# A change to a kernel

A Trainium2 kernel in raw Bass. Each change is traced through the code before it is run; then its result is given, and at the end why.

## The inputs

From the reference program:

~~~python
D_MODEL = 1024
BATCH = 1
SEQ = 256
DEPTH = 2
HEAD_DIM = 64
N_MIX_HEADS = D_MODEL // HEAD_DIM
CONV_WIDTH = D_MODEL // 4
CONV_GROUPS = CONV_WIDTH // HEAD_DIM
RET_HEADS = (N_MIX_HEADS - CONV_GROUPS) // 2
MOBA_HEADS = N_MIX_HEADS - CONV_GROUPS - RET_HEADS
RET_WIDTH = RET_HEADS * HEAD_DIM
MOBA_WIDTH = MOBA_HEADS * HEAD_DIM
IN_COLS = 4 * RET_WIDTH + 3 * MOBA_WIDTH + 3 * CONV_WIDTH
CONV_K = 3
RET_CHUNK = 128
MOBA_BLOCK = 256
MOBA_TOPK = 3
MOBA_Q_CHUNK = 16
REL_BUCKETS = 32
REL_MAX_DIST = 128
ROPE_BASE = 10000.0
D_FF = 256 * ((8 * D_MODEL // 3 + 255) // 256)
DN_ALPHA = (2.0 * DEPTH) ** 0.25
DN_BETA = (8.0 * DEPTH) ** -0.25
LN_EPS = 1e-5
F32 = jnp.float32
CTX_LEN = 256
GRID_W = 64
N_Q_HEADS = 8
N_KV_HEADS = 2
GQA_GROUP = N_Q_HEADS // N_KV_HEADS
Q_WIDTH = N_Q_HEADS * HEAD_DIM
KV_WIDTH = N_KV_HEADS * HEAD_DIM
CONV_WIDTH_2 = D_MODEL - Q_WIDTH
CONV_KERNEL = 31
IN_COLS_2 = Q_WIDTH + 2 * KV_WIDTH + 2 * CONV_WIDTH_2
Q_BLOCK = 128
def setup_inputs(seed=0):
    out = dict(first_inputs(seed))
    for name, value in second_inputs(seed + 1).items():
        if name != "x":
            out[name + "_2"] = value
    return out
def setup_inputs(seed=0):
    import zlib
    import numpy as np
    out = dict(_drawn_inputs(seed))
    spreads = {}
    factors = {'rel_bias': 3.522,
     'q_gain_2': 8.0,
     'k_gain_2': 8.0,
     'conv_b_2': 3.861,
     'ln_g_2': 4.602,
     'ln_b_2': 5.14,
     'beta_attn_2': 5.265,
     'beta_conv_2': 5.383,
     'final_g_2': 2.825}
    for name, (base, spread) in spreads.items():
        noise = np.random.default_rng([zlib.crc32(name.encode()), seed]).standard_normal(out[name].shape)
        drawn = base * np.exp(spread * noise) if base else spread * noise
        out[name] = __import__('jax').numpy.asarray(drawn.astype(out[name].dtype))
    for name, factor in factors.items():
        out[name] = (out[name] * factor).astype(out[name].dtype)
    return out
~~~

## The kernel

This version passes the check below. Parts that the changes do not touch are left out, as marked.

~~~python
from collections import namedtuple
from contextlib import ExitStack
import concourse.bass as bass
import numpy as np
from concourse import mybir
F32 = mybir.dt.float32
I32 = mybir.dt.int32
U32 = mybir.dt.uint32
ALU = mybir.AluOpType
ACT = mybir.ActivationFunctionType
AX = mybir.AxisListType.X
P = 128
D = 1024
S = 256
TT = S // P
DK = D // P
L = 2
HD = 64
RET_H, MOBA_H = 6, 6
# ... lines 20 to 29 left out
CW2, TAPS2 = 512, 31
# ... lines 31 to 34 left out
EH, EK, TOPK = 8, 128, 16
PICKS = EH * TOPK
# ... lines 37 to 39 left out
RING = 8
BESIDE = RING + TT
# ... lines 42 to 56 left out
ROW_AT, TURNS_TAKEN, LAST_USE = ring_plan(256)
NSCALE = 4
TAP_HEADS = 12
def taps_at(i):
    return range(TAPS2 * i // TAP_HEADS, TAPS2 * (i + 1) // TAP_HEADS)
LEFT = 26
LEFT_FIRST, LEFT_SECOND = 5, 8
FOUND = [(0, 0, 1), (0, 1, 2)] + [(t, 2 * q, 2 * q + 2) for t in range(TT) for q in range(4) if t + q]
UPS = 3
WS = 4
WCOL = 4096
MODS_N, MODP, MODW = 6, 4, D // 4
# ... lines 69 to 77 left out
PER_LAYER = ("inputs_loaded rows_loaded late_rows_loaded stored groups_done dve_step silu_ready gates_loaded stat_ready "
             "root_ready norm_ready xT_ready cols_ready proj_ready conv_in_ready rot_ready qkT_ready max_ready probs_ready "
             "probsT_ready ret_ready conv_ready conv_read pad_ready diag_ready act_in_ready act_out_ready merged_ready "
             "catT_ready mix_read y_scale_ready y_read h_ready picksT_ready keysT_ready score_read up_read conv_done "
             "gelu_done hidden_ready picks_ready rows_used gelu_ready coef_ready weights_spread scaled_rows_used scale_ready "
             "h_copied sums_added down_read").split()
# ... lines 84 to 91 left out
    def of(self, *name):
        return self.at[name]
class Banks:
    def __init__(self, pe, banks):
        self.pe, self.banks, self.i, self.read_out = pe, banks, 0, {}
    def take(self, sem, value):
        b = self.banks[self.i % len(self.banks)]
        self.i += 1
        self.hold(b, sem, value)
# ... lines 101 to 105 left out
        self.banks, self.i = [x for x in self.in_turn() if x != b], 0
    def put_back(self, b):
        self.banks, self.i = [b] + self.in_turn(), 0
    def hold(self, b, sem, value):
        if b in self.read_out:
            self.pe.wait_ge(*self.read_out[b])
        self.read_out[b] = (sem, value)
# ... lines 113 to 126 left out
def program(nc, A, out):
    with ExitStack() as ctx:
        named = {}
        def sem(name):
            return ctx.enter_context(nc.semaphore(name))
        def sbuf(name, shape, dt=F32, at=None):
# ... lines 133 to 135 left out
        mod_stored = [sem(f"mod_stored{i}") for i in range(2)]
        row_landed = [sem(f"row_landed{i}") for i in range(BESIDE)]
        pair_landed = [sem(f"pair_landed{i}") for i in range(PLACES)]
        first_loaded = [sem(f"first_loaded{i}") for i in range(WS)]
# ... lines 140 to 146 stand in the diff
        mod_loaded = [sem(f"mod_loaded{i}") for i in range(3)]
        mod_bias_loaded = sem("mod_bias_loaded")
        keys_loaded = sem("keys_loaded")
        up_loaded = [sem(f"up_loaded{i}") for i in range(UPS)]
        down_loaded = [sem(f"down_loaded{i}") for i in range(2)]
        left_used = sem("left_used")
        beside_used = sem("beside_used")
        ctx_loaded = sem("ctx_loaded")
        tables_loaded = sem("tables_loaded")
        final_loaded = sem("final_loaded")
        final_ready = sem("final_ready")
        out_stored = sem("out_stored")
        def layer_signals(which):
            return Signals(weights_loaded=[sem(f"weights_loaded{i}_{which}") for i in range(WS)],
                           **{name: sem(f"{name}_{which}") for name in PER_LAYER})
        layers = [layer_signals(l) for l in range(L)]
        first_and_last = [(one.weights_loaded[0].num, one[-1].num) for one in layers]
        def clear_layer(pool, l):
            pool.sem_clear(range(first_and_last[l][0], first_and_last[l][1] + 1))
            pool.sem_inc(cleared, 1)
        mod_dram = nc.dram_tensor("mod_dram", (L, 2, 6 * D), F32, kind="Internal").ap()
        rel_dram = nc.dram_tensor("rel_dram", (MOBA_H, 2 * S - 1), F32, kind="Internal")
        bias_dram = nc.dram_tensor("bias_dram", (P, MOBA_H * 3 * P), F32, kind="Internal").ap()
# ... lines 170 to 178 left out
        X = sbuf("X", [P, TT, D])
        W = sbuf("W", [P, WS, WCOL])
        XT = sbuf("XT", [P, DK, S])
        CT = sbuf("CT", [P, DK, S])
        ROWS = sbuf("ROWS", [P, RING, D])
        H = sbuf("H", [P, TT, D])
# ... lines 185 to 187 left out
        WGT = sbuf("WGT", [P, TT, PICKS])
        DOT = sbuf("DOT", [P, TT, PICKS])
        ONE = sbuf("ONE", [1, 32])
        G = sbuf("G", [P, MOBA_H * 3 * P])
        RAW = sbuf("RAW", [3 * FT + 6, P])
        SC = DOT[:].rearrange("p t n -> p (t n)").rearrange("p (k m) -> p k m", k=DK)
        XF = X[:].rearrange("p t d -> p (t d)")
        MODB = XF[0:1, 0:D]
        MODS = XF[:, D:D + 2 * MODW].rearrange("p (i n) -> p i n", i=2)
        COEF = sbuf("COEF", [P, TT, PICKS])
        BASE = sbuf("BASE", [P, 1])
# ... lines 199 to 203 left out
        PS = ctx.enter_context(nc.psum_tensor("PS", [P, 8, 512], F32))
        x_dram = A["x"].rearrange("o (t p) d -> p (o t) d", p=P)
# ... lines 206 to 209 left out
        def wview(name, l, o, n):
            return A[name][:, D * o:D * (o + n)].rearrange("l (p k n) -> l p k n", p=P, k=DK)[l]
# ... lines 212 to 220 left out
        def transposes(pe, s, banks, groups, name, src, n_k, sem_, base, width=P):
# ... lines 222 to 241 left out
        def first_load(sp, c, layer):
            if layer < L:
                name, n = "w_in", 512
                sp.dma_start(wslot(c, DK, n), wview(name, layer, c * 512, n)).then_inc(first_loaded[c], 16)
            else:
                name, o, n = CHUNKS2[c]
                sp.dma_start(wslot(c, DK, n), wview(name, layer - L, o, n)).then_inc(first_loaded[c], 16)
# ... lines 249 to 253 left out
        def small_rows(sp, l):
# ... lines 255 to 259 left out
            for i, name in enumerate(("ln_g_2", "ln_b_2")):
                sp.dma_start(LNR[:, i, :], A[name].rearrange("(o l) n -> l o n", o=1)[l].to_broadcast([P, CW2])).then_inc(gains_loaded, 16)
        def raw_load(sp, l):
            sp.dma_start(RAW[0:3 * FT, :], A["ffn_conv_w"].rearrange("l k (f p) -> l (k f) p", p=P)[l]).then_inc(raw_loaded, 16)
            sp.dma_start(RAW[3 * FT:3 * FT + 6, :], A["conv_w"].rearrange("l k (f p) -> l (k f) p", p=P)[l]).then_inc(raw_loaded, 16)
# ... lines 265 to 286 left out
        def left_in(engine, i):
            slot = left_slot(i)
            beside = (L * 2 * PICKS - LEFT - 1 - slot) // BESIDE + 1
            engine.wait_ge(row_landed[slot], 16 * (beside + (1 if i < RING else 2 + (i - RING) // (RING - 2))))
# ... lines 291 to 325 left out
        def mod_pe(pe, s, banks, groups, g):
# ... lines 327 to 338 left out
            ins.then_inc(s.groups_done, groups.mark("mod", g))
            groups.at["mod", g, "bank"] = b
        def mod_act(act, s, groups, g):
            act.wait_ge(s.groups_done, groups.of("mod", g))
            if g >= 2:
                act.wait_ge(mod_stored[g % 2], 32 * (g // 2))
            nc.scalar.copy(mod_rows_of(g), PS[:, groups.at["mod", g, "bank"], 0:MODW]).then_inc(mod_read, 1)
            act.wait_ge(mod_read, g + 1)
# ... lines 347 to 358 left out
        def stream_buffers(ph, latent):
# ... lines 360 to 379 left out
            AR = ROWS[:].rearrange("p k d -> p (k d)")
# ... lines 381 to 428 left out
        def stream_pe_in(pe, s, banks, groups, B, beside=None, first=0, turned=0):
            for i, (c, t) in enumerate(PROJ2_ORDER):
# ... lines 431 to 438 left out
                matmul_rows(pe, b, (0, n), lambda k: XT[:, k, t * P:(t + 1) * P],
                            lambda k: wslot(c, DK, n)[:, k, :], DK).then_inc(s.groups_done, groups.mark("proj", c, t))
                groups.at["proj", c, t, "bank"] = b
            for j in range(8):
# ... lines 443 to 446 left out
                matmul_rows(pe, b, (0, S), lambda k: wslot(c, DK, 512)[:, k, (j % 4) * P:(j % 4 + 1) * P],
                            lambda k: XT[:, k, :], DK).then_inc(s.groups_done, groups.mark("u", j))
# ... lines 449 to 454 left out
        def context_mixer_pe(pe, s, banks, groups, B, beside):
# ... lines 456 to 507 left out
            for t in range(TT):
                for c in range(2):
# ... lines 510 to 512 left out
                    matmul_rows(pe, b, (0, 512), lambda k: CT[:, 4 + k, t * P:(t + 1) * P],
                                lambda k: wslot(c, DK, 512)[:, 4 + k, :], 4).then_inc(s.groups_done, groups.mark("y", c, t))
# ... lines 515 to 526 left out
            for t in range(TT):
                for c in range(2):
                    b = banks.take(s.mix_read, t * 2 + c + 1)
                    matmul_rows(pe, b, (0, 512), lambda k: CT[:, k, t * P:(t + 1) * P],
                                lambda k: wslot(c, DK, 512)[:, k, :], 4).then_inc(s.groups_done, groups.mark("mix", c, t))
# ... lines 532 to 540 left out
        def peer_pe(pe, s, banks, groups, B, heads, first=0):
# ... lines 542 to 581 left out
        def latent_mixer_pe(pe, s, banks, groups, B, first):
# ... lines 583 to 631 left out
            def product(name, t, c, sem, value):
# ... lines 633 to 636 left out
                b = banks.take(sem, value)
                matmul_rows(pe, b, (0, 512), lambda k: CT[:, k0 + k, t * P:(t + 1) * P],
                            lambda k: wslot(c, DK, 512)[:, k0 + k, :], 4).then_inc(s.groups_done, groups.mark("product", name, t, c))
# ... lines 640 to 708 left out
        def stream_sp(sp, s, groups, B, l, who, beside=None, first=0, left=False, before=None):
# ... lines 710 to 864 left out
        def latent_mixer_act(act, s, groups, B, left):
# ... lines 866 to 913 left out
            for c in range(2):
                b = bank("product", "O", 0, c)
                nc.scalar.activation(H[:, 0, c * 512:(c + 1) * 512], PS[:, b, :], ACT.Copy, scale=ri[:, 0, 0:1]).then_inc(s.y_read, 1)
# ... lines 917 to 928 left out
            for c in range(2):
                b = bank("product", "Y", 1, c)
                nc.scalar.copy(H[:, 1, c * 512:(c + 1) * 512], PS[:, b, :]).then_inc(s.y_read, 1)
# ... lines 932 to 936 left out
            def second_h():
                act.wait_ge(s.score_read, 2 * heads_up_to(HEADS2, TT - 1, EH))
# ... lines 939 to 950 left out
        def copy_h(s, t):
            nc.scalar.copy(h_of(t), H[:, t, :]).then_inc(s.h_copied, 1)
        def softmax_act(act, s, B, t, h0, h1, searched):
            act.wait_ge(s.act_in_ready, searched)
            e = B["EI"][:, 2 + t, h0 * TOPK:h1 * TOPK]
            nc.scalar.activation(e, e, ACT.Exp).then_inc(s.act_out_ready, 1)
# ... lines 957 to 959 left out
        def stream_pool(pool, s, groups, B, left=False):
            if left:
                for i in range(LEFT):
                    if i >= RING:
                        pool.wait_ge(left_used, i - RING + 3)
# ... lines 965 to 1088 left out
        def context_mixer_dve(dve, s, link, norms, groups, B, SRC):
# ... lines 1090 to 1092 left out
            def conv_norm(step):
# ... lines 1094 to 1104 left out
                else:
                    dve.wait_ge(s.conv_read, TT)
                    link(nc.vector.tensor_tensor(B["Y"], B["Y"], LNR[:, 0:1, :].to_broadcast([P, TT, CW2]), ALU.mult))
                    nc.vector.tensor_tensor(B["Y"], B["Y"], LNR[:, 1:2, :].to_broadcast([P, TT, CW2]), ALU.add).then_inc(s.act_in_ready, 1)
# ... lines 1109 to 1134 left out
            for t in range(TT):
                dve.wait_ge(s.y_read, 2 * t + 2)
                for c in range(2):
                    dve.wait_ge(s.groups_done, groups.of("mix", c, t))
                    cols = slice(c * 512, (c + 1) * 512)
                    nc.vector.scalar_tensor_tensor(H[:, t, cols], PS[:, groups.at["mix", c, t, "bank"], :], o_scale[:, t:t + 1],
                                                   H[:, t, cols], ALU.mult, ALU.add).then_inc(s.mix_read, 1)
                dve.wait_ge(s.mix_read, 2 * t + 2)
                link(nc.vector.tensor_tensor(H[:, t, :], H[:, t, :], B["ROW"][0], ALU.mult))
                nc.vector.tensor_tensor(SRC[:, t, :], SRC[:, t, :], H[:, t, :], ALU.add).then_inc(s.merged_ready, 1)
# ... lines 1145 to 1147 left out
                nc.vector.tensor_tensor(H[:, t, :], H[:, t, :], B["ROW"][1], ALU.add).then_inc(s.h_ready, 1)
        def latent_mixer_dve(dve, s, link, norms, groups, B, SRC):
# ... lines 1150 to 1176 left out
            def add_product(name, t, c, scale):
# ... lines 1178 to 1180 left out
                nc.vector.scalar_tensor_tensor(H[:, t, cols], PS[:, groups.at["product", name, t, c, "bank"], :], scale,
                                               H[:, t, cols], ALU.mult, ALU.add).then_inc(s.mix_read, 1)
            def onto_x(t):
                nc.vector.tensor_tensor(SRC[:, t, :], SRC[:, t, :], H[:, t, :], ALU.add).then_inc(s.merged_ready, 1)
# ... lines 1185 to 1188 left out
            def shifted_h(t):
                nc.vector.tensor_tensor(H[:, t, :], H[:, t, :], B["ROW"][1], ALU.add).then_inc(s.h_ready, 1)
# ... lines 1191 to 1239 left out
        def search_for(dve, s, link, B, heads, latent, silus):
# ... lines 1241 to 1253 left out
            def search_keys(t, h0, h1):
                dve.wait_ge(s.score_read, 2 * heads_up_to(heads, t, h1))
# ... lines 1256 to 1355 left out
        with ExitStack() as ph:
            BC = stream_buffers(ph, False)
            CX = sbuf("CX", [P, TT, D], at=ph)
            of_context = Groups()
            AR = ROWS[:].rearrange("p k d -> p (k d)")
# ... lines 1361 to 1364 left out
            VF, EIF = (BC[name][:].rearrange("p t n -> p (t n)") for name in ("V", "EI"))
            SCR = BC["BV"][:].rearrange("p h k -> p (h k)")[0:16, :]
            SCS = BC["TF"][:].rearrange("p g k -> p (g k)")[0:16, 0:P]
            REL = BC["TV"][:].rearrange("p g k -> p (g k)")[0:REL_BUCKETS + 1, 0:MOBA_H]
            BUCK = EIF[0:REL_BUCKETS + 1, 0:2 * S - 1]
            RELT = VF[0:MOBA_H, 0:2 * S - 1]
            NB = 3 * P
            HANK = [AR[:, 6 * D + h * NB:6 * D + (h + 1) * NB] for h in range(5)] + [BC["PROJ2"][:, D:D + NB]]
            of_setup = Groups()
            BIAS_BEHIND = 8
            def setup_pe(pe, banks):
# ... lines 1376 to 1384 left out
                nc.tensor.matmul(PS[0:MOBA_H, b, 0:2 * S - 1], REL, BUCK, start=True, stop=True).then_inc(s.groups_done, groups.mark("rel"))
# ... lines 1386 to 1389 left out
            def bias_pe(pe, banks):
                s, groups = layers[0], of_setup
                pe.wait_ge(s.late_rows_loaded, 12 * 16)
                for h in range(MOBA_H):
# ... lines 1394 to 1399 stand in the diff
                        src = bass.AP(rel_dram, h * (2 * S - 1) + first, [[1, P], [1, n]])
                        sp.dma_start(HANK[h][:, o:o + n], src).then_inc(layers[0].late_rows_loaded, 16)
            def bias_act(act):
                s, groups = layers[0], of_setup
                for h in range(MOBA_H):
# ... lines 1405 to 1412 stand in the diff
                sp.dma_start(SCR[8:16, :], A["c_ctx_2"].rearrange("(k p) -> k p", p=P)).then_inc(s.inputs_loaded, 16)
                sp.dma_start(C[:], A["consts"]).then_inc(consts_loaded, 16)
                for g in range(MOD_SETUP):
                    mod_bias(sp, g)
                sp.dma_start(CX[:], ctx_dram).then_inc(ctx_loaded, 16)
                for g in range(MOD_SETUP):
                    mod_load(sp, g)
# ... lines 1420 to 1425 stand in the diff
            def setup_act(act):
                s, groups = layers[0], of_setup
# ... lines 1428 to 1432 left out
                nc.scalar.copy(RELT, PS[0:MOBA_H, groups.at["rel", "bank"], 0:2 * S - 1]).then_inc(s.proj_ready, 1)
                act.wait_ge(s.proj_ready, 1)
                act.dma_start(rel_dram.ap(), RELT).then_inc(s.stored, 16)
# ... lines 1436 to 1439 left out
            def setup_dve(dve):
# ... lines 1441 to 1443 left out
                link(nc.vector.memset(SC, 0.0))
# ... lines 1445 to 1449 left out
                nc.vector.tensor_copy(SC[:, :, 0:2], PS[:, groups.at["sc", "bank"], 0:16].rearrange("p (w k) -> p k w", w=2)).then_inc(s.cols_ready, 1)
            def context_pe_cols(pe, banks):
                s, groups = layers[1], of_context
# ... lines 1453 to 1459 left out
                for g in range(MOD_SETUP):
                    pe.wait_ge(mod_read, g + 1)
# ... lines 1462 to 1466 left out
            def context_dve_cols(dve):
# ... lines 1468 to 1473 left out
                nc.vector.tensor_copy(BC["COLC"][:].rearrange("p j n -> p (j n)"), PS[:, groups.at["cols", "bank"], 0:136]).then_inc(s.cols_ready, 1)
# ... lines 1475 to 1489 left out
            def context_sp(sp):
                s, groups = layers[1], of_context
                setup_sp(sp)
                def beside(late_chunk, gates):
# ... lines 1494 to 1497 left out
                    sp.wait_ge(s.groups_done, groups.of("mod", 2))
                    mod_bias(sp, 3)
                    sp.wait_ge(s.groups_done, groups.of("mod", 3))
# ... lines 1501 to 1503 left out
                    sp.wait_ge(s.groups_done, groups.of("mod", 4))
# ... lines 1505 to 1509 left out
                stream_sp(sp, s, groups, BC, 0, 1, beside, first=1)
# ... lines 1511 to 1515 left out
                sp.dma_start(cx_dram, CXF).then_inc(s.stored, 16)
                sp.wait_ge(s.h_ready, TT)
                mod_load_piece(sp, 6, 2)
                sp.wait_ge(s.stored, 16)
                mod_load_piece(sp, 6, 3)
                sp.wait_ge(s.groups_done, groups.of("mod", 5))
                mod_bias(sp, 6)
                mod_load(sp, 7)
# ... lines 1524 to 1530 stand in the diff
                sp.wait_ge(s.groups_done, groups.of("mod", 6))
                mod_bias(sp, 7)
                mod_load(sp, 9)
                sp.wait_ge(s.groups_done, groups.of("mod", 7))
                mod_bias(sp, 8)
                mod_load(sp, 10)
                sp.wait_ge(s.groups_done, groups.of("mod", 8))
                mod_bias(sp, 9)
                mod_load(sp, 11)
                sp.wait_ge(s.groups_done, groups.of("mod", 9))
                mod_bias(sp, 10)
                sp.wait_ge(s.groups_done, groups.of("mod", 10))
# ... lines 1543 to 1554 stand in the diff
                    mod_act(act, s, groups, MOD_SETUP + i)
                setup_act(act)
                stream_act_in(act, s, groups, BC, S, beside, rooted=TT)
# ... lines 1558 to 1568 stand in the diff
                setup_dve(dve)
                dve.wait_ge(consts_loaded, 16)
                dve.wait_ge(ctx_loaded, 16)
# ... lines 1572 to 1576 left out
                for t in range(TT):
                    stream_dve_norm(dve, s, norms, BC, CX, t)
                context_dve_cols(dve)
                dve.wait_ge(layers[0].stored, 16)
                stream_dve_in(dve, s, link, norms, groups, BC, CX, 0, False, 0, turned=TT)
                context_mixer_dve(dve, s, link, norms, groups, BC, CX)
                search_keys, search_pairs, softmax_tail = search_for(dve, s, link, BC, HEADS, False, 1)
                for t in range(TT):
                    for h0, h1 in HEADS[t]:
                        search_keys(t, h0, h1)
                    search_pairs(t, 0, EH)
                for t in range(TT):
                    softmax_tail(t, 0, EH, t)
            def context_pool(pool):
                s, groups = layers[1], of_context
                pool.wait_ge(consts_loaded, 16)
                stream_pool(pool, s, groups, BC)
        with ExitStack() as ph:
            PROJ = sbuf("PROJ1", [P, TT, QKV1], at=ph)
            DEC = sbuf("DEC", [P, RET_H, 3 * P], at=ph)
            BIAS = G[:].rearrange("p (h n) -> p h n", h=MOBA_H)
# ... lines 1598 to 1626 left out
            def up_half(i, half):
                s, o = (2 + half, 2) if i % UPS == 0 else (UPS - 1 - i % UPS, 2 * half)
                return W[:, s, o * D:o * D + DK * 2 * P].rearrange("p (k n) -> p k n", k=DK)
            PROJ_CH = [(o, min(512, QKV1 - o)) for o in range(0, QKV1, 512)]
            CONV_CH = [(QKV1, 512), (QKV1 + 512, 256)]
# ... lines 1632 to 1637 stand in the diff
            PROJ_ORDER = [(c, t) for t in range(TT) for c in range(3)] + [(c, t) for c in range(3, NPC) for t in range(TT)]
            TURNS = {0: 0, 2: 1}
            of_first = [Groups() for _ in range(L)]
            def first_pe(pe):
                for l in range(L):
                    s, groups = layers[l], of_first[l]
                    banks = Banks(pe, [0, 1, 2, 3])
                    if l == 0:
# ... lines 1646 to 1652 stand in the diff
                    b = banks.take(s.cols_ready, 1)
                    nc.tensor.transpose(PS[:, b, 0:3 * FT + 6], RAW[:], ident[0:3 * FT + 6, 0:3 * FT + 6]).then_inc(
                        s.groups_done, groups.mark("cols"))
                    for i, (c, t) in enumerate(PROJ_ORDER):
                        n = PROJ_CH[c][1]
                        if i in TURNS:
# ... lines 1659 to 1661 left out
                            for j in range(2):
                                b = banks.take(s.xT_ready, u * 2 + j + 1)
                                for k in range(4):
                                    o = (4 * j + k) * P
                                    ins = nc.tensor.transpose(PS[:, b, k * P:(k + 1) * P], X[:, u, o:o + P], ident)
# ... lines 1667 to 1673 left out
                        matmul_rows(pe, b, (0, n), lambda k: XT[:, k, t * P:(t + 1) * P],
                                    lambda k: wslot(c % WS, DK, n)[:, k, :], DK).then_inc(
                            s.groups_done, groups.mark("proj", c, t))
                        groups.at["proj", c, t, "bank"] = b
                    for j in range(6):
# ... lines 1679 to 1683 left out
                        matmul_rows(pe, b, (0, S), lambda k: wslot(c % WS, DK, n)[:, k, (j % 4) * P:(j % 4 + 1) * P],
                                    lambda k: XT[:, k, :], DK).then_inc(s.groups_done, groups.mark("u", j))
# ... lines 1686 to 1743 left out
                    for t in range(TT):
                        for c in range(2):
# ... lines 1746 to 1748 left out
                            matmul_rows(pe, b, (0, 512), lambda k: CT[:, k, t * P:(t + 1) * P],
                                        lambda k: wslot(c, DK, 512)[:, k, :], DK).then_inc(
                                s.groups_done, groups.mark("mix", c, t))
                            groups.at["mix", c, t, "bank"] = b
                    for t in range(TT):
# ... lines 1754 to 1761 left out
                        if t == 1:
                            pe.wait_ge(beside_used, 2 * PICKS * l + EARLY + TURNED + (RET_H + MOBA_H) * PER_HEAD + LATE)
# ... lines 1764 to 1795 left out
            def first_sp(sp):
                for l in range(L):
                    s, groups = layers[l], of_first[l]
                    if l == 0:
                        sp.wait_ge(cleared, 1)
                        sp.wait_ge(layers[1].act_out_ready, 1 + TT)
                        sp.wait_ge(layers[1].weights_spread, TT)
                    else:
                        sp.wait_ge(cleared, 2)
                        sp.wait_ge(layers[0].stored, 16)
                    def load(c):
                        name, o, n = ("w_in", *IN_CH[c]) if c < 8 else ("w_out", (c - 8) * 512, 512)
                        sp.dma_start(wslot(c % WS, DK, n), wview(name, l, o, n)).then_inc(s.weights_loaded[c % WS], 16)
# ... lines 1809 to 1814 stand in the diff
                        load(c)
                        if c == 4 and l + 1 < L:
                            raw_load(sp, l + 1)
                    up_v = A["w_up"].rearrange("l (f h p k n) -> l f h p k n", h=2, p=P, k=DK, n=2 * P)[l]
# ... lines 1819 to 1829 left out
                    sp.wait_ge(s.groups_done, groups.of("ms", MOBA_H - 1))
# ... lines 1831 to 1833 left out
                    if l == L - 1:
                        sp.wait_ge(s.act_in_ready, MOBA_H)
# ... lines 1836 to 1856 left out
                    if l == 0:
                        sp.wait_ge(beside_used, 2 * PICKS)
                        sp.dma_start(cs_dram[l], PROD[:]).then_inc(s.stored, 16)
            def first_act(act):
# ... lines 1861 to 1863 left out
                def x_turned(l, t):
                    for j in range(2):
                        b = bank(l, "xT", t, j)
                        nc.scalar.copy(XT[:, 4 * j:4 * j + 4, t * P:(t + 1) * P], PS[:, b, :].rearrange("p (k s) -> p k s", k=4)
                                       ).then_inc(layers[l].xT_ready, 1)
# ... lines 1869 to 1881 stand in the diff
                            x_turned(l, TURNS[i])
                        o, n = PROJ_CH[c]
                        b = bank(l, "proj", c, t)
                        nc.scalar.copy(PROJ[:, t, o:o + n], PS[:, b, 0:n]).then_inc(s.proj_ready, 1)
                        if l and i == 0:
                            h_in_psum(l)
                    for j in range(6):
                        b = bank(l, "u", j)
                        nc.scalar.copy(CONV[:, j, :], PS[:, b, 0:S]).then_inc(s.conv_in_ready, 1)
# ... lines 1891 to 1893 left out
                    for j in range(3):
                        b = bank(l, "mqk", j)
                        nc.scalar.copy(MT(2 * j), PS[:, b, 0:S])
                        nc.scalar.copy(MT(2 * j + 1), PS[:, b, S:2 * S]).then_inc(s.qkT_ready, 1)
                    for j in range(3):
                        b = bank(l, "rqk", j)
                        nc.scalar.copy(RT[:, 2 * j:2 * j + 2, :].rearrange("p k s -> p (k s)"), PS[:, b, :]).then_inc(s.qkT_ready, 1)
                    root(act, s, TT * RET_H, 0, 1.0 / HD, 0)
                    for i in range(MOBA_H):
# ... lines 1903 to 1905 left out
                        nc.scalar.activation(PR[:, i % 2, P:3 * P], PR[:, i % 2, P:3 * P], ACT.Exp, bias=NM[:, 2 * i + 1:2 * i + 2],
                                             accum_out=SUM[:, 0, MOBA_H + i:MOBA_H + i + 1]).then_inc(s.probs_ready, 1)
                    for name, k0 in (("yT", 0), ("oT", 3)):
                        for j in range(2):
                            b = bank(l, name, j)
                            n = 2 - j
                            nc.scalar.copy(CT[:, k0 + 2 * j:k0 + 2 * j + n, :].rearrange("p k s -> p (k s)"), PS[:, b, 0:n * S]).then_inc(s.catT_ready, 1)
                    for t in range(TT):
                        root(act, s, 1, 1 + t, 1.0, 0)
                    for t in range(TT):
                        for j in range(2):
                            b = bank(l, "x1T", t, j)
                            nc.scalar.copy(XT[:, 4 * j:4 * j + 4, t * P:(t + 1) * P], PS[:, b, :].rearrange("p (k s) -> p k s", k=4)
                                           ).then_inc(s.xT_ready, 1)
                    def hidden(i, r):
                        act.wait_ge(s.groups_done, of_first[l].of("up", i, 0))
                        act.wait_ge(s.conv_done, max(i, 1))
                        nc.scalar.copy(APAD[:, r, :, 2:2 + S], PS[:, 2 * r, :].rearrange("p (j s) -> p j s", j=2)).then_inc(s.up_read, 1)
                        act.wait_ge(s.conv_done, i + 2)
                        nc.scalar.activation(HC[:, r], HC[:, r], ACT.Gelu).then_inc(s.gelu_done, 1)
                    for i in range(PAIRS):
                        if i == len(DOTS) - 1:
                            act.wait_ge(beside_used, 2 * PICKS * l + PICKS)
                            nc.scalar.activation(DOT[:, 0, :], DOT[:, 0, :], ACT.Gelu).then_inc(s.gelu_ready, 1)
                        hidden(i, i % 2)
                    for t in range(TT):
                        root(act, s, 1, 3 + t, 1.0, 0)
                        if t == 0 and l + 1 < L:
                            act.wait_ge(cleared, 2)
# ... lines 1935 to 1937 left out
            def first_dve(dve):
                def columns(l):
                    dve.wait_ge(layers[l].groups_done, of_first[l].of("cols"))
                    nc.vector.tensor_copy(COLS[:], PS[:, 0, 0:3 * FT + 6]).then_inc(layers[l].cols_ready, 1)
                for l in range(L):
                    s, groups = layers[l], of_first[l]
                    link = dve_chain(dve, s)
# ... lines 1945 to 1951 stand in the diff
                            beside_in(dve, l, m)
                            nc.vector.tensor_tensor_reduce(beside_slot(l, m), beside_slot(l, m), h, 1.0, 0.0, ALU.mult, ALU.add,
                                                           DOT[:, 0, m:m + 1]).then_inc(beside_used, 1)
                        taken["dots"] += n
                    def sums(n):
                        for m in range(taken["sums"], taken["sums"] + n):
                            slot, coef, total = beside_slot(l, PICKS + m), COEF[:, 0, m:m + 1], H[:, 0, :] if l else PROD[:]
# ... lines 1959 to 1962 left out
                                dve.wait_ge(beside_used, 2 * PICKS * l + PICKS + m)
                                nc.vector.scalar_tensor_tensor(total, slot, coef, total, ALU.mult, ALU.add).then_inc(beside_used, 1)
# ... lines 1965 to 1971 stand in the diff
                    qr = QROT.rearrange("p t (h d) -> p t h d", h=12)
                    for half, (f1, f2, op) in enumerate(((cos, sin, ALU.subtract), (sin, cos, ALU.add))):
# ... lines 1974 to 1979 left out
                    dots(TURNED, in_psum)
# ... lines 1981 to 2041 left out
                    dve.wait_ge(s.groups_done, groups.of("pv", MOBA_H - 1))
# ... lines 2043 to 2046 left out
                    def norm(t, halves, i, rows):
# ... lines 2048 to 2059 left out
                        nc.vector.tensor_tensor(X[:, t, :], X[:, t, :], PROJ[:, 1, rows:rows + D], ALU.add).then_inc(s.h_ready, 1)
# ... lines 2061 to 2105 left out
                    for t in range(TT):
                        if t:
                            sums(PICKS - (LEFT if l else 0) - taken["sums"])
# ... lines 2109 to 2112 left out
                        if t == 0 and l + 1 < L:
                            dve.wait_ge(cleared, 2)
                            columns(l + 1)
                        if l + 1 == L:
                            latent_dve_head(dve, t)
            def first_pool(pool):
                for l in range(L):
                    fetches = 2 * PICKS - (LEFT if l else 0)
# ... lines 2121 to 2132 stand in the diff
                                pool.wait_ge(layers[0].stored, 16)
                            clear_layer(pool, 1 - l)
                        if l * 2 * PICKS + n >= BESIDE:
# ... lines 2136 to 2140 left out
        AR = ROWS[:].rearrange("p k d -> p (k d)")
        KX = AR[:, 0:2 * D].rearrange("p (t d) -> p t d", t=TT)
        KS = AR[:, 2 * D:4 * D].rearrange("p (t d) -> p t d", t=TT)
        KGATE = AR[:, 4 * D:5 * D]
        KVS = AR[:, 5 * D:5 * D + TT * 2 * KVW].rearrange("p (t n) -> p t n", t=TT)
        KD = AR[:, 6 * D:6 * D + TT * 2 * KVW].rearrange("p (t h c d) -> p t h c d", t=TT, h=KVH, c=2)
# ... lines 2147 to 2152 left out
        def keys_pe_rows(pe, s, banks, groups):
            pe.wait_ge(s.norm_ready, 2 * TT)
            transposes(pe, s, banks, groups, "kxT", lambda t, k: KS[:, t, k * P:(k + 1) * P], DK, s.xT_ready, 8)
        def keys_pe_proj(pe, s, banks, groups):
            pe.wait_ge(s.xT_ready, 12)
            for t in range(TT):
                b = banks.take(s.proj_ready, 4 + t + 1)
                matmul_rows(pe, b, (0, 2 * KVW), lambda k: XT[:, k, t * P:(t + 1) * P], lambda k: KW[:, k, :], DK).then_inc(
# ... lines 2161 to 2165 left out
        def keys_sp(sp, s, B):
            sp.wait_ge(s.picks_ready, TT * EH)
            sp.wait_ge(s.stored, 16)
# ... lines 2169 to 2182 left out
        def keys_act_proj(act, s, groups):
            for t in range(TT):
                act.wait_ge(s.groups_done, groups.of("kproj", t))
                nc.scalar.copy(KVS[:, t, :], PS[:, groups.at["kproj", t, "bank"], 0:2 * KVW]).then_inc(s.proj_ready, 1)
        def keys_act_turn(act, s, groups, B):
            act.wait_ge(s.groups_done, groups.of("kT", 0))
            nc.scalar.copy(B["KTC"][:, 1], PS[:, groups.at["kT", 0, "bank"], :].rearrange("p (k s) -> p k s", k=KVH)).then_inc(s.qkT_ready, 1)
# ... lines 2190 to 2230 left out
        with ExitStack() as ph:
# ... lines 2232 to 2235 left out
            def latent_pe(pe):
                for l in range(L):
                    s, groups = layers[l], of_layer[l]
                    if l == 0:
                        pe.wait_ge(cleared, 3)
# ... lines 2241 to 2251 left out
                    for n in range(TT * PICKS):
# ... lines 2253 to 2268 left out
                        if l + 1 < L and n == NEXT_COLS:
                            ahead = Banks(pe, [2, 3, 4, 5])
                            ahead.read_out = dict(banks.read_out)
                            pe.wait_ge(cleared, 4)
# ... lines 2273 to 2283 left out
            def latent_sp(sp):
                for l in range(L):
# ... lines 2286 to 2291 left out
                    sp.wait_ge(cleared, 3 + l)
# ... lines 2293 to 2305 left out
                for t in range(TT):
                    sp.wait_ge(final_ready, t + 1)
                    sp.dma_start(out_dram[:, t, :], X[:, t, :]).then_inc(out_stored, 16)
                sp.wait_ge(out_stored, 16 * TT)
            def latent_act_head(act):
                act.wait_ge(cleared, 3)
                stream_act_head(act, layers[0], of_layer[0], B, 0)
            def latent_act(act):
                for l in range(L):
# ... lines 2315 to 2321 left out
                    for n in range(TT * PICKS):
# ... lines 2323 to 2337 left out
                        if l + 1 < L and n == NEXT_ROOT:
                            act.wait_ge(cleared, 4)
# ... lines 2340 to 2346 left out
                        nc.scalar.activation(DOT[:, t, one], DOT[:, t, one], ACT.Gelu).then_inc(s.gelu_ready, 1)
                        act.wait_ge(s.weights_spread, group_of(n) + 1)
                        act.wait_ge(s.gelu_ready, n + 1)
                        nc.scalar.activation(COEF[:, t, one], DOT[:, t, one], ACT.Copy, scale=WGT[:, t, one]).then_inc(s.coef_ready, 1)
# ... lines 2351 to 2356 left out
            def latent_dve_head(dve, t):
                if t == 0:
                    dve.wait_ge(cleared, 3)
# ... lines 2360 to 2368 left out
            def latent_dve(dve):
                def final(t):
# ... lines 2371 to 2373 left out
                    nc.vector.scalar_tensor_tensor(X[:, t, :], X[:, t, :], r[:, 0:1], FG[:], ALU.mult, ALU.mult).then_inc(final_ready, 1)
                for l in range(L):
# ... lines 2376 to 2383 left out
                    def onto_stream(t):
# ... lines 2385 to 2388 left out
                        nc.vector.tensor_tensor(X[:, t, :], X[:, t, :], ACC[:, t, :], ALU.add).then_inc(s.sums_added, 1)
# ... lines 2390 to 2393 left out
                    for n in range(TT * PICKS):
                        t, m = divmod(n, PICKS)
                        if m == 0:
                            dve.wait_ge(s.h_copied, t + 1)
# ... lines 2398 to 2414 left out
                        if l + 1 < L and n == NEXT_STAT:
                            dve.wait_ge(cleared, 4)
# ... lines 2417 to 2487 left out
    row, col = np.arange(S) // 64, np.arange(S) % 64
# ... lines 2489 to 2515 left out
def chunked(given):
    w = {n: by_chunk(given[n], [512] * (given[n].shape[-1] // 512)) for n in ("w_out", "w_o_2", "peer_wq_2")}
    mod = given["w_mod_2"].reshape(L, DK, P, MODS_N, MODP, MODW)
# ... lines 2519 to 2547 left out
~~~

## The check

Each version is built for the chip and then run in the instruction-level simulator with its race detector on. The run must end, and the outputs must be finite and agree with the reference within bounds. A version can fail by a data race, a semaphore race, a deadlock, NaN or inf, wrong values, a read of memory that it has not written, or a refusal by the build. The simulator fills memory that was never written with NaN and refuses most reads of bytes that still belong to an earlier tile.

## Change 1, to the kernel above

~~~diff
--- before.py
+++ after.py
@@ -140,7 +140,7 @@
         raw_loaded = sem("raw_loaded")
         small_loaded = sem("small_loaded")
         gains_loaded = sem("gains_loaded")
-        x_loaded = sem("x_loaded")
+        bias_stored = sem("bias_stored")
         cleared = sem("cleared")
         consts_loaded = sem("consts_loaded")
         mod_read = sem("mod_read")
@@ -1394,6 +1394,8 @@
                     b = banks.take(s.score_read, h + 1)
                     nc.tensor.matmul(PS[:, b, 0:NB], flip, HANK[h], start=True, stop=True).then_inc(s.groups_done, groups.mark("bias", h))
                     groups.at["bias", h, "bank"] = b
+                pe.wait_ge(s.score_read, MOBA_H)
+                banks.read_out.clear()
             def bias_sp(sp):
                 for h in range(MOBA_H):
                     for first, n, o in ((P, P, 0), (0, 2 * P, P)):
@@ -1405,8 +1407,8 @@
                     act.wait_ge(s.groups_done, groups.of("bias", h))
                     nc.scalar.copy(HANK[h], PS[:, groups.at["bias", h, "bank"], 0:NB]).then_inc(s.score_read, 1)
                 act.wait_ge(s.score_read, MOBA_H)
-                act.dma_start(bias_dram[:, 0:5 * NB], AR[:, 6 * D:6 * D + 5 * NB]).then_inc(s.stored, 16)
-                act.dma_start(bias_dram[:, 5 * NB:6 * NB], HANK[5]).then_inc(s.stored, 16)
+                act.dma_start(bias_dram[:, 0:5 * NB], AR[:, 6 * D:6 * D + 5 * NB]).then_inc(bias_stored, 16)
+                act.dma_start(bias_dram[:, 5 * NB:6 * NB], HANK[5]).then_inc(bias_stored, 16)
             def setup_sp(sp):
                 s = layers[0]
                 sp.dma_start(SCR[0:8, :], A["c_2"].rearrange("o (k p) -> (o k) p", p=P)).then_inc(s.inputs_loaded, 16)
@@ -1420,6 +1422,7 @@
                 small_rows(sp, 0)
                 for c in range(WS):
                     first_load(sp, c, L)
+                raw_load(sp, 0)
                 sp.wait_ge(s.groups_done, of_setup.of("mod", MOD_SETUP - 1))
                 mod_bias(sp, MOD_SETUP)
                 mod_load(sp, MOD_SETUP)
@@ -1524,7 +1527,7 @@
                 sp.wait_ge(s.groups_done, groups.of("pq", TT - 1, 1))
                 mod_load(sp, 8)
                 mod_stored_to(sp, 5)
-                sp.dma_start(X[:], x_dram).then_inc(x_loaded, 16)
+                sp.dma_start(X[:], x_dram).then_inc(ctx_loaded, 16)
                 sp.wait_ge(s.groups_done, groups.of("ps", TT - 1, 1, 1))
                 sp.wait_ge(layers[0].stored, 16)
                 bias_sp(sp)
@@ -1543,12 +1546,12 @@
                 mod_bias(sp, 11)
                 for c in (0, 1):
                     first_load(sp, c, 0)
-                sp.wait_ge(layers[0].stored, 3 * 16)
-                raw_load(sp, 0)
                 sp.wait_ge(s.groups_done, groups.of("mod", 11))
                 for c in (2, 3):
                     first_load(sp, c, 0)
                 mod_stored_to(sp, 11)
+            def first_h_in_psum(act, l):
+                nc.scalar.copy(PS[:, 6:8, :].rearrange("p n d -> p (n d)"), H[:, l, :]).then_inc(layers[l].h_copied, 1)
             def context_act(act):
                 s, groups = layers[1], of_context
                 def beside(i):
@@ -1558,11 +1561,15 @@
                 act.wait_ge(consts_loaded, 16)
                 context_mixer_act(act, s, groups, BC, beside)
                 for g in range(MOD_BESIDE, L * MODS_N):
+                    if g == L * MODS_N - 2:
+                        for t in range(TT):
+                            softmax_act(act, s, BC, t, 0, EH, 1 + t + 1)
+                    if g == L * MODS_N - 1:
+                        act.wait_ge(cleared, 1)
+                        first_h_in_psum(act, 0)
                     mod_act(act, s, groups, g)
                     if g == BIAS_BEHIND:
                         bias_act(act)
-                for t in range(TT):
-                    softmax_act(act, s, BC, t, 0, EH, 1 + t + 1)
                 mod_stored_to(act, L * MODS_N - 1)
             def context_dve(dve):
                 s, groups = layers[1], of_context
@@ -1632,6 +1639,7 @@
             IN_CH = PROJ_CH + CONV_CH
             NPC = len(PROJ_CH)
             EARLY, TURNED, PER_HEAD, LATE = 42, 6, 2, 24
+            BEFORE_COLUMNS = 6
             DOTS = [8, 12, 12]
             SUMS = [[15] * 8, [13] * 3 + [12] * 5]
             BEHIND = 2
@@ -1646,7 +1654,7 @@
                         pe.wait_ge(cleared, 1)
                         pe.wait_ge(layers[1].act_out_ready, 1 + TT)
                         pe.wait_ge(layers[1].weights_spread, TT)
-                        pe.wait_ge(x_loaded, 16)
+                        pe.wait_ge(ctx_loaded, 2 * 16)
                     else:
                         pe.wait_ge(cleared, 2)
                     pe.wait_ge(raw_loaded, 16 * 2 * (l + 1))
@@ -1809,6 +1817,7 @@
                     last = [("proj", c, 1) for c in range(NPC)]
                     if l == 0:
                         sp.dma_start(DEC[:].rearrange("p h n -> p (h n)"), A["decay"]).then_inc(tables_loaded, 16)
+                        sp.wait_ge(bias_stored, 2 * 16)
                         sp.dma_start(G[:], bias_dram).then_inc(tables_loaded, 16)
                     for c in range(4, 10):
                         sp.wait_ge(s.groups_done, groups.of(*last[c - 4]))
@@ -1869,13 +1878,12 @@
                 def h_in_psum(l):
                     if l:
                         act.wait_ge(layers[l - 1].down_read, 2 * TT)
-                    nc.scalar.copy(PS[:, 6:8, :].rearrange("p n d -> p (n d)"), H[:, l, :]).then_inc(layers[l].h_copied, 1)
+                    first_h_in_psum(act, l)
                 for l in range(L):
                     s = layers[l]
                     if l == 0:
                         act.wait_ge(cleared, 1)
                         act.wait_ge(layers[1].weights_spread, TT)
-                        h_in_psum(l)
                         x_turned(l, 0)
                     for i, (c, t) in enumerate(PROJ_ORDER):
                         if i in TURNS and TURNS[i]:
@@ -1945,7 +1953,6 @@
                     if l == 0:
                         dve.wait_ge(cleared, 1)
                         nc.vector.tensor_scalar(ALPHAI[:], ident, ALPHA, None, ALU.mult)
-                        columns(l)
                     taken = {"dots": 0, "sums": 0}
                     def dots(n, h):
                         for m in range(taken["dots"], taken["dots"] + n):
@@ -1965,7 +1972,10 @@
                         taken["sums"] += n
                     in_psum = PS[:, 6:8, :].rearrange("p n d -> p (n d)")
                     dve.wait_ge(s.h_copied, 1)
-                    dots(EARLY, in_psum)
+                    if l == 0:
+                        dots(BEFORE_COLUMNS, in_psum)
+                        columns(l)
+                    dots(EARLY - taken["dots"], in_psum)
                     dve.wait_ge(s.proj_ready, TT * NPC)
                     cos, sin = (angles(c).to_broadcast([P, TT, 12, 32]) for c in (C_COS1, C_SIN1))
                     qk = PROJ[:, :, 0:2 * RW].rearrange("p t (h d) -> p t h d", h=12)
@@ -2121,12 +2131,13 @@
                     for n in range(fetches):
                         if l == 0 and n == 2:
                             pool.wait_ge(raw_loaded, 16 * 2)
-                            pool.wait_ge(layers[1].groups_done, of_context.of("mod", L * MODS_N - 1))
+                            pool.wait_ge(layers[1].groups_done, of_context.of("mod", 9))
+                            pool.wait_ge(mod_read, 10)
                             clear_layer(pool, 0)
                         if l == 0 and n in (0, 2):
                             pool.wait_ge(layers[1].picks_ready, 1 + n // 2)
-                        if l == 0 and n == RING:
-                            pool.wait_ge(layers[1].groups_done, of_context.of("mod", 9))
+                        if l == 0 and n == 6:
+                            pool.wait_ge(bias_stored, 2 * 16)
                         if n == PICKS + 40:
                             pool.wait_ge(layers[l].groups_done, of_first[l].of("mix", 1, TT - 1))
                             if l:
~~~

### Trace

1. Hunks in order.
 - `x_loaded` becomes `bias_stored`.
 - `bias_pe` gains a wait on `score_read` and `banks.read_out.clear()`.
 - `bias_act` stores HANK with `bias_stored`.
 - `raw_load(sp, 0)` moves into `setup_sp`, and its wait on `layers[0].stored` at 48 goes.
 - The X load counts on `ctx_loaded`.
 - A new `first_h_in_psum` writes PSUM banks 6 and 7 in `context_act`, before `mod_act` of g = 11. The softmax moves before `mod_act` of g = 10.
 - PE waits `ctx_loaded` at 32.
 - SP waits `bias_stored` before G.
 - DVE does 6 dots before `columns(0)`.
 - The pool clears layer 0 after group mod 9 and `mod_read` 10, no longer after mod 11. It waits `bias_stored` at n = 6, and its n = 8 wait goes.

2. `ctx_loaded`. CX adds 16, and DVE waits for 16. X is issued by SP only after `groups.of("pq", TT - 1, 1)`, which comes from normalised CX and so follows DVE's wait. PE's `2 * 16` needs both loads, each complete. No increment of the second can meet the first wait. Closed.

3. Clear of layer 0. Can one of its waits still be pending?
 - ACT waits `s.score_read, MOBA_H` in `bias_act`, which runs after `mod_act(8)`. `mod_read` reaches 10 by the g = 9 copy, issued later on the same queue, so ACT has passed that wait.
 - SP's `layers[0].stored` at 16 comes before `bias_sp`, whose loads feed `late_rows_loaded` and the flips, so it is passed too.
 - PE's call of `bias_pe` is left out. Its new wait and the emptied `read_out` leave no later take waiting on layer 0's `score_read`.
 - The first increment of `h_copied` on layer 0 follows `act.wait_ge(cleared, 1)`.
 The printed lines show no race of the clear.

4. Does `read_out.clear()` lose a PSUM hold? `score_read` at 6 is given by the last ACT copy. ScalarE is strict FIFO, so the earlier mod copies have been read by then. Mix banks read by DVE precede the h chain that feeds the scores. Nothing printed is left open.

5. Deadlock? ACT at g = 10 waits `act_in_ready` up to 3, from DVE's searches, which need scores ACT copied earlier. ACT at g = 11 waits `cleared` 1. The pool needs `raw_loaded` 32 (issued at setup), `picks_ready` 1, mod 9 and `mod_read` 10, all reachable. The pool at n = 6 needs `bias_stored` 32, issued after mod 8. DVE's six dots need rows 0 to 5, fetched before or without that wait. PE's reuse of bank 0 waits `cols_ready`, which follows those six dots. No cycle.

6. Ring rows against HANK. HANK[0..4] occupies AR from 6·1024 = 6144 to 6144 + 5·384 = 8064, so ring rows 6 and 7. The pool fetches n = 6 and 7 after `pool.wait_ge(bias_stored, 2 * 16)`. Rows 0 to 5 do not touch HANK. That wait closes it. The dropped n = 8 wait on mod 9 is covered at n = 2.

7. What did the old clear order besides semaphores? The pool waited for `of_context.of("mod", L * MODS_N - 1)`, group 11, before clearing. Every `cleared` 1 waiter was therefore behind the last mod matmul. Which buffers does that matmul read? `SC = DOT[:]...rearrange("p (k m) -> p k m", k=DK)`: DOT has 2·128 = 256 columns, so SC is [128, 8, 32]. `setup_dve` fills it with `tensor_copy(SC[:, :, 0:2], ...)`, the silu columns for the modulations. ONE is [1, 32], matching m = 32 for the bias row. The operand lines of `mod_pe` are left out, but SC is the vector that all mod groups multiply, group 11 included.

8. DVE in the first phase, l = 0: `dve.wait_ge(cleared, 1)`, ALPHAI, `dve.wait_ge(s.h_copied, 1)`, then `dots(BEFORE_COLUMNS, in_psum)`. For m = 0 the `tensor_tensor_reduce` writes `DOT[:, 0, 0:1]`, which is SC[:, 0, 0]; m = 1 writes SC[:, 0, 1]. Both hold live inputs of group 11.

9. Is DVE behind mod 11 by another route?
 - Of the modulation work, `cleared` 1 needs only mod 9 and `mod_read` 10.
 - `h_copied` 1 comes from `first_h_in_psum(act, 0)`, placed before `mod_act` of g = 11, whose wait on group 11 comes later on ACT. It follows only `mod_act(10)`.
 - `beside_in` waits for rows 0 to 5, fetched by the pool behind mod 9, `picks_ready` 2 and `raw_loaded`.
 None carries group 11. PE also needs `mod_load(sp, 11)`, issued only after group 8, so group 11 can well be late. The wait on `groups.of("cols")` in `columns(0)` would order DVE after all context matmuls, but it now follows the six dots. In the old code, `columns(0)` came first and the pool waited for mod 11 too. The write of DOT is unordered against PE's read of SC.

10. PSUM. `act_out_ready` 3 used to follow `mod_act(11)` on ACT; it now follows only `mod_act(9)`. PE starts its first-phase transposes in banks 0, 1, 2 with a fresh `Banks(pe, [0, 1, 2, 3])`. It is not held by `mod_read` 11 or 12 in any printed line. The ACT write of banks 6 and 7 is likewise unordered with group 11. Only banks 4 or 5 for group 11 would avoid both, and the context bank list is left out, so this stays a possibility.

11. HANK[5]. It lies in `BC["PROJ2"][:, D:D+NB]`, and its store used to be awaited by SP before `raw_load`, hence by PE. Now PE and ACT reach the PROJ copies with no wait on `bias_stored`, and the DEC load stands ahead of SP's wait. Whether PROJ or DEC lies on those bytes depends on an allocation left out. A second possibility of the same kind.

12. Weighing. Steps 7 to 9 rest on the printed alias and waits: DVE's first dots overwrite the silu vector that group 11 may still be reading. The missing edge exists on every schedule, and a race detector should report it before wrong modulation values matter. Steps 10 and 11 would be of the same class. The forecast is a data race.

Verdict before the run: it fails with a data race (chance of passing: 10 in 100).

### Result

The version failed with a data race.

~~~text
RaceCondition: Single-core race (core 0)
READ(DOT) without proper synchronization with prior op WRITE(DOT) which is DVE instruction #500, but this READ is only synchronized with DVE instructions through #185.
Prior Instruction I-13070 : DVE TENSOR_TENSOR_REDUCE wait:S[row_landed0]>=16 out=[dt.float32@ROWS_set:[[8192, 128], [1, 1024]], dt.float32@DOT_set:[[256, 128], [1, 1]]] in=[dt.float32@ROWS_set:[[8192, 128], [1, 1024]], dt.float32@PS_set+3072:[[4096, 128], [1, 1024]], 0, 1] isa_opcode=174 verify=True op_name=TENSOR_TENSOR_REDUCE rd1_en=True subdim=0 shape=CustomDveShape.TTSS imm2=0.0 row=1 perf_max=0 stateful=False 
Current Instruction I-1167 :  PE Matmult wait:S[mod_bias_loaded]>=192 out=[dt.float32@PS_set+1536:[[4096, 32], [1, 256]]] in=[dt.float32@W_set+8192:[[16384, 128], [1, 256]], dt.float32@DOT_set:[[256, 128], [1, 32]]] start_tensor_calc=True stop_tensor_calc=False tile_size=(128, 32) tile_position=(0, 0) 
~~~

## Trying a fix

Steps 7 to 9 found it: DVE #500 writes DOT in the first dots; PE I-1167, with `mod_bias_loaded` 192 = 12·16, is group 11. DVE needs that group's count. Steps 10 and 11 likely lose `mod_read` 12 and `bias_stored` ordering, mended too.

~~~diff
--- before.py
+++ after.py
@@ -1656,4 +1656,5 @@
                         pe.wait_ge(layers[1].weights_spread, TT)
                         pe.wait_ge(ctx_loaded, 2 * 16)
+                        pe.wait_ge(mod_read, L * MODS_N)
                     else:
                         pe.wait_ge(cleared, 2)
@@ -1974,4 +1975,5 @@
                     dve.wait_ge(s.h_copied, 1)
                     if l == 0:
+                        dve.wait_ge(layers[1].groups_done, of_context.of("mod", L * MODS_N - 1))
                         dots(BEFORE_COLUMNS, in_psum)
                         columns(l)
@@ -2134,9 +2136,8 @@
                             pool.wait_ge(layers[1].groups_done, of_context.of("mod", 9))
                             pool.wait_ge(mod_read, 10)
+                            pool.wait_ge(bias_stored, 2 * 16)
                             clear_layer(pool, 0)
                         if l == 0 and n in (0, 2):
                             pool.wait_ge(layers[1].picks_ready, 1 + n // 2)
-                        if l == 0 and n == 6:
-                            pool.wait_ge(bias_stored, 2 * 16)
                         if n == PICKS + 40:
                             pool.wait_ge(layers[l].groups_done, of_first[l].of("mix", 1, TT - 1))
~~~

DVE now writes DOT only after the last modulation matmul has read SC. PE reuses banks after all 12 modulation copies, and `cleared` 1 again implies that both bias stores have landed. None of these waits needs later work of its waiter, so no cycle appears. Layer 1 is cleared only after a first-phase mix group, well past the new DVE wait. A second race behind a left-out line, on banks 6 and 7 or the early clear, is the main risk. Chance of passing: 80 in 100.

The patched version passed the check.

The pass confirms that a DVE wait on group 11 cures the reported race; on a chip the patched version was not run. The `mod_read` and `bias_stored` hunks rest on guesses at left-out lines, and no run tested them alone. The patch gives up dots beside group 11, PE's start before ACT's last copy, and fetching rows 2 to 5 before the bias stores land. Putting `columns(l)` back before the dots would also order DOT.

## Why change 1 failed

Before the change these things protected the silu columns: the pool waited for the last modulation group before `clear_layer(pool, 0)`, `columns(l)` stood ahead of every dot, ACT raised the `h_copied` that DVE awaits before its dots only after its own `mod_act` of group 11, and ACT ran the softmax, whose `act_out_ready` DVE awaits in `softmax_tail`, only after that `mod_act` too. The change removed them all.

Rule: the engines run independently, ordered only by semaphores (the Trainium skill's overview page). A write through one name of a buffer must follow the last read through its alias. A chip can be harmed too: group 11 would multiply overwritten silu columns (not run).

The trace in hindsight. The forecast was right, and steps 7 to 9 decided it. Step 9 is false in one detail: "rows 0 to 5, fetched by the pool behind mod 9". The mod 9 wait stands at n == 2, so rows 0 and 1 are fetched before it, with only `picks_ready` 1; the reported write used row 0.

Step 10 rested on a left-out bank list. Output offset 1536 is bank 3, so ACT's copy into banks 6 and 7 misses group 11. Its sentence "Only banks 4 or 5 for group 11 would avoid both" is false: bank 3 is outside both 6 and 7 and the banks 0, 1, 2 that the step itself gives to the first transposes. The bank of group 10 stays unprinted; the patched version closes that doubt with `pe.wait_ge(mod_read, L * MODS_N)`.

Step 11 rested on an unprinted allocation. The patched version holds `cleared` 1 behind both bias stores, which covers DEC and the PROJ copies alike. Whether either doubt was a real race, no run shows.

To carry over. When a change moves a semaphore clear or a wait earlier, list every buffer the old wait protected, aliases such as `SC` in `DOT` included, and check that the first write on each released engine still follows the last read.
